# A change to a kernel

A Trainium2 kernel in Tile. Each change is traced through the code before it is run; then its result is given, and at the end why.

## The inputs

From the reference program:

~~~python
D_MODEL = 1024
BATCH = 1
SEQ = 1024
DEPTH = 2
A_WIDTH = D_MODEL // 4
A_GROUPS = 4
A_KERNEL = 31
B_HEADS = 4
B_HEAD_DIM = D_MODEL // 16
B_WIDTH = B_HEADS * 2 * B_HEAD_DIM
C_WIDTH = D_MODEL // 4
C_HEADS = 4
C_HEAD_DIM = C_WIDTH // C_HEADS
CHUNK = 128
MIX_WIDTH = A_WIDTH + B_WIDTH + C_WIDTH
IN_WIDTH = 2 * A_WIDTH + 3 * B_WIDTH + 2 * C_WIDTH
FFN_DIM = ((8 * D_MODEL // 3 + 127) // 128) * 128
FFN_KERNEL = 3
ROPE_THETA = 10000.0
ATTN_BLOCK = 128
LN_EPS = 1e-5
DEEPNORM_ALPHA = (2 * DEPTH) ** 0.25
DEEPNORM_BETA = (8 * DEPTH) ** -0.25
kernel_name = "hybrid_conv_diffattn_gmlp_deepnorm"
_first_inputs = setup_inputs
_narrow_inputs = setup_inputs
~~~

The reference program's inputs, by name, type and shape:

~~~text
x: float32 [1, 1024, 1024]
c: float32 [1, 1024]
positions: int32 [1, 1024]
w_ada: float32 [2, 1024, 6144]
b_ada: float32 [2, 6144]
w_in: float32 [2, 1024, 2560]
b_in: float32 [2, 2560]
conv_a_w: float32 [2, 31, 256]
conv_a_b: float32 [2, 256]
gn_a_g: float32 [2, 256]
gn_a_b: float32 [2, 256]
lam_p: float32 [2, 4, 64]
subln_g: float32 [2, 128]
ln_c_g: float32 [2, 256]
ln_c_b: float32 [2, 256]
w_sp: float32 [2, 4, 128, 128]
b_sp: float32 [2, 4, 128]
w_out: float32 [2, 1024, 1024]
b_out: float32 [2, 1024]
w_up: float32 [2, 1024, 5632]
b_up: float32 [2, 5632]
conv_f_w: float32 [2, 3, 5632]
conv_f_b: float32 [2, 5632]
w_down: float32 [2, 2816, 1024]
b_down: float32 [2, 1024]
ln_g: float32 [2, 2, 1024]
ln_b: float32 [2, 2, 1024]
~~~

## The kernel

This version passes the check below. Parts that the changes do not touch are left out, as marked.

~~~python
import math
from collections import deque
from itertools import chain
from contextlib import ExitStack, nullcontext
import numpy as np
import concourse.bass as bass
import concourse.tile as tile
from concourse import mybir
from concourse.masks import make_identity
F32 = mybir.dt.float32
F32R = mybir.dt.float32r
BF16 = mybir.dt.bfloat16
I32 = mybir.dt.int32
AF = mybir.ActivationFunctionType
ALU = mybir.AluOpType
AX = mybir.AxisListType
P = 128
D = 1024
S = 1024
L = 2
KT = D // P
NT = S // P
FF = 2816
NF = FF // P
EPS = 1e-5
ALPHA = (2 * L) ** 0.25
NEG = -1.0e30
KA = (0, 1, 6, 7)
PC = {}
def _pc(name, n, off=[0]):
    PC[name] = off[0]
    off[0] += n
# ... lines 33 to 36 left out
NPC = PC["bdn"] + 8
ZT = {"a": 0, "g": 2, "q": 4, "k": 8}
class Trunk:
    def __init__(self, ctx, tc, a):
        self.tc, self.nc, self.a = tc, tc.nc, a
        self.bufs = {"Xa": 2, "Xb": 2, "Xc": 4, "Ya": 8, "Yb": 4, "Yc": 4, "Ra": 4, "Rb": 4, "tmp": 4, "raw": 3, "rows": 3}
        self.pages = ctx.enter_context(tc.tile_pool(name="pages", bufs=1))
        self.const = ctx.enter_context(tc.tile_pool(name="const", bufs=1))
        self.small = ctx.enter_context(tc.tile_pool(name="small", bufs=2))
        self.ps_ctx = None
        self.mark = None
        self.dram = ctx.enter_context(tc.tile_pool(name="dram", bufs=1, space=bass.MemoryType.DRAM))
        self.uid = 0
        self.bg = deque()
        self.bg_off = 250
    def nm(self, s):
        self.uid += 1
        return f"{s}_{self.uid}"
    def page(self, tag, nm, dt=F32, shape=(P, 1024)):
        return self.pages.tile(list(shape), dt, tag=tag, name=self.nm(nm), bufs=self.bufs[tag])
    def psum(self, mm, bank, fill=0):
        if self.ps_ctx:
            self.ps_ctx.close()
        self.ps_ctx = ExitStack()
        self.ps = self.ps_ctx.enter_context(
            self.tc.tile_pool(name=self.nm("ps"), bufs=1, space=bass.MemoryType.PSUM, reuse_waits="tile"))
        self.psb = {"mm": mm, "bank": bank, "fill": fill}
    def mm(self, nm):
        return self.ps.tile([P, 1024], F32, tag="mm", name=self.nm(nm), bufs=self.psb["mm"])
    def bank(self, nm, tag="bank"):
        tag = tag if self.psb[tag] else "bank"
        return self.ps.tile([P, 512], F32, tag=tag, name=self.nm(nm), bufs=self.psb[tag])
    def sm(self, nm, shape, dt=F32, bufs=2):
        return self.small.tile(list(shape), dt, tag=nm, name=self.nm(nm), bufs=bufs)
    def cst(self, nm, shape, dt=F32):
        return self.const.tile(list(shape), dt, tag=nm, name=nm, bufs=1)
    def pump(self, n):
        with self.tc.high_priority(offset=-self.bg_off):
            while n > 0 and self.bg:
                try:
                    self.step(self.bg[0])
                    n -= 1
                except StopIteration:
                    self.bg.popleft()
    def step(self, gen):
        if self.mark is None:
            next(gen)
        else:
            with self.tc.issue_after(self.mark.ins):
                next(gen)
    def mix(self, a, b):
        live = [a, b]
        while live:
            for g in list(live):
                try:
                    with self.tc.high_priority(offset=-600 if g is b else 0):
                        next(g)
                    yield
                except StopIteration:
                    live.remove(g)
    def drain_bg(self):
        self.pump(1 << 30)
    def split(self, hi, lo, src, lo_eng=None):
        nc = self.nc
        nc.scalar.copy(hi, src)
        (lo_eng or nc.gpsimd).tensor_tensor(out=lo, in0=src, in1=hi.bitcast(F32), op=ALU.subtract)
    def mm3(self, ps, lh, ll, rh, rl, first, last):
        mm = self.nc.tensor.matmul
        mm(ps, lh, rh, start=first, stop=False)
        mm(ps, lh, rl, start=False, stop=False)
        mm(ps, ll, rh, start=False, stop=last)
    def rsqrt(self, var, out):
        nc = self.nc
        n = var.shape[-1]
        nc.vector.tensor_scalar(out=out, in0=var, scalar1=EPS, scalar2=None, op0=ALU.add)
        nc.gpsimd.tensor_tensor(out=out, in0=out, in1=self.mhalf[:, :n], op=ALU.pow)
    def rsqrt_vec(self, var, y, t):
        v = self.nc.vector
        v.tensor_scalar(out=var, in0=var, scalar1=EPS, scalar2=None, op0=ALU.add)
        yi = y.bitcast(I32)
        v.tensor_scalar(out=yi, in0=var.bitcast(I32), scalar1=1, scalar2=None, op0=ALU.logical_shift_right)
        v.tensor_scalar(out=yi, in0=yi, scalar1=-1, scalar2=0x5F3759DF, op0=ALU.mult, op1=ALU.add)
        for _ in range(3):
            v.tensor_tensor(out=t, in0=y, in1=y, op=ALU.mult)
            v.tensor_tensor(out=t, in0=t, in1=var, op=ALU.mult)
            v.tensor_scalar(out=t, in0=t, scalar1=-0.5, scalar2=1.5, op0=ALU.mult, op1=ALU.add)
            v.tensor_tensor(out=y, in0=y, in1=t, op=ALU.mult)
    def col(self, l, nm, i=0, n=1):
        o = PC[nm] + i
        return self.pc[l][:, o:o + n]
    def setup(self):
# ... lines 128 to 132 left out
        self.maskb = self.cst("maskb", [P, P], BF16)
        nc.gpsimd.memset(self.maskb, 0.0)
        nc.gpsimd.affine_select(out=self.maskb, in_=self.maskb, pattern=[[-1, P]], compare_op=ALU.is_ge, fill=NEG,
                                base=0, channel_multiplier=1)
        self.ones = self.cst("ones", [P, 1])
# ... lines 138 to 152 left out
        d = lambda nm, sh, dt=F32: self.dram.tile(list(sh), dt, name=nm, tag=nm, bufs=1)
        self.d_trig = d("d_trig", [2, P, S])
        self.d_q = [d(f"d_q{l}", [4, P, 2, S]) for l in range(L)]
        self.d_k = [d(f"d_k{l}", [4, P, 2, S]) for l in range(L)]
        self.d_v = [d(f"d_v{l}", [4, P, NT, P]) for l in range(L)]
        self.d_yb = [d(f"d_yb{l}", [2, P, S]) for l in range(L)]
        self.d_xb = d("d_xb", [NT, P, D])
        self.d_act = [d(f"d_act{l}", [NF, P, S]) for l in range(L)]
        self.d_r = [d(f"d_r{l}", [NT, P, D]) for l in range(L)]
        self.d_gab = d("d_gab", [L, 2, 2 * KT, P])
    def lam_cols(self):
# ... lines 164 to 173 left out
        for l in range(L):
            init = 0.8 - 0.6 * math.exp(-0.3 * l)
            nl = self.cst(f"nlam{l}", [P, 1])
            nc.vector.tensor_tensor(out=nl, in0=e[:, l, 1:2], in1=e[:, l, 0:1], op=ALU.subtract)
            nc.vector.tensor_scalar(out=nl, in0=nl, scalar1=-init, scalar2=None, op0=ALU.add)
            self.nlam.append(nl)
# ... lines 180 to 216 left out
    def mod_acc(self, l, idx):
        nc = self.nc
        tag, atag = self.mod_cfg
        acc = self.mod_tile[-1] if tag is None else self.page(atag, "macc")
        for k in range(KT):
            raw = self.mod_tile[k % (len(self.mod_tile) - 1)] if tag is None else self.page(tag, "wada")
            nc.sync.dma_start(raw, self.a["w_ada"][l, k * P:(k + 1) * P, idx * D:(idx + 1) * D])
            ck = self.cact[:, k:k + 1]
# ... lines 225 to 230 left out
    def mod_col(self, l, idx, out):
        nc = self.nc
        acc = yield from self.mod_acc(l, idx)
        pb = self.bank("modp", "fill" if self.mod_cfg[0] else "bank")
        for k in range(KT):
            nc.tensor.matmul(pb[:, k:k + 1], acc[:, k * P:(k + 1) * P], self.ones, start=True, stop=True)
        nc.vector.tensor_tensor(out=out, in0=pb[:, 0:KT], in1=self.col(l, "bada", idx * 8, 8), op=ALU.add)
        yield
    def mod_row(self, l, idx, g):
# ... lines 240 to 246 left out
        else:
            pl, pw = (l, 0) if g == 1 else (l - 1, 1)
            nc.vector.scalar_tensor_tensor(out=ga[:, 1], in0=self.col(pl, "lnb", pw * 8, 8), scalar=ALPHA, in1=ga[:, 1],
                                           op0=ALU.mult, op1=ALU.add)
        pt = self.bank("gatet", "fill")
        nc.tensor.transpose(pt[0:2 * KT, 0:P], ga.rearrange("p a k -> p (a k)"), self.ident)
        gr = self.page(self.mod_cfg[1], "gater", shape=(2 * KT, P)) if self.mod_cfg[1] else self.mod_tile[-1][:2 * KT, :P]
# ... lines 254 to 256 left out
    def affine_cols(self, l, w):
        nc = self.nc
        sc, sh = self.modc[l, w, "sc"], self.modc[l, w, "sh"]
        nc.vector.tensor_scalar(out=sc, in0=sc, scalar1=1.0, scalar2=None, op0=ALU.add)
        if l or w:
            pl, pw = (l, 0) if w == 1 else (l - 1, 1)
            g, b = self.col(pl, "lng", pw * 8, 8), self.col(pl, "lnb", pw * 8, 8)
            t = self.sm("afft", [P, 8])
            nc.vector.tensor_tensor(out=t, in0=b, in1=sc, op=ALU.mult)
            nc.vector.tensor_tensor(out=sh, in0=sh, in1=t, op=ALU.add)
            nc.vector.tensor_tensor(out=sc, in0=sc, in1=g, op=ALU.mult)
# ... lines 268 to 277 left out
                yield from self.mod_col(l, idx, self.modc[l, w, "sc"])
            else:
                yield from self.mod_row(l, idx, w)
    def alloc_h(self, X):
        flat = []
        for tag, n in ((X + "a", 4), (X + "a", 4), (X + "b", 2), (X + "b", 2), (X + "c", 1), (X + "c", 1), (X + "c", 1),
                       (X + "c", 1)):
            g = self.page(tag, "h", F32R, (P, n, 1024))
            flat += [g[:, i] for i in range(n)]
        return flat[:KT], flat[KT:]
    def to_h(self, rows, H, half, sc, sh, w):
        nc = self.nc
        hi, lo = H
        sl = slice(half * 512, (half + 1) * 512)
        for k in range(KT):
            pb = self.bank("tr")
            for j in range(4):
                nc.tensor.transpose(pb[:, j * P:(j + 1) * P], rows[half * 4 + j][:, k * P:(k + 1) * P], self.ident)
            self.evac_h(pb, H, k, sl, sc, sh, "dp" if w == 0 and k % 2 else "ad")
    def evac_h(self, pb, H, k, sl, sc, sh, mode):
        nc = self.nc
        hi, lo = H
        hf = self.page("tmp", "hf", shape=(P, 512))
        self.evac_mark = nc.scalar.activation(out=hf, in_=pb, func=AF.Identity, scale=sc[:, k:k + 1], bias=sh[:, k:k + 1])
        eng = {"a": nc.scalar, "d": nc.vector, "p": nc.gpsimd}
        if mode[0] == "a":
            self.evac_mark = nc.scalar.copy(hi[k][:, sl], hf)
        else:
            nc.vector.tensor_copy(hi[k][:, sl], hf)
        eng[mode[1]].tensor_tensor(out=lo[k][:, sl], in0=hf, in1=hi[k][:, sl].bitcast(F32), op=ALU.subtract)
    def ln_rows(self, r, act=False):
        nc = self.nc
        st = self.sm("lnst", [P, 2, 6], bufs=3)
        for h in range(2):
            nc.vector.bn_stats(out=st[:, h], in_=r[:, h * 512:(h + 1) * 512])
        mv = self.sm("lnmv", [P, 2], bufs=3)
        nc.vector.bn_aggr(out=mv, in_=st)
        rs = self.sm("lnrs", [P, 1], bufs=3)
        self.rsqrt(mv[:, 1:2], rs)
        if act:
            nm = self.sm("lnnm", [P, 1], bufs=3)
            self.mark = nc.vector.scalar_tensor_tensor(out=nm, in0=mv[:, 0:1], scalar=-1.0, in1=rs, op0=ALU.mult,
                                                       op1=ALU.mult)
            nc.scalar.activation(out=r, in_=r, func=AF.Identity, scale=rs, bias=nm)
        else:
            self.mark = nc.vector.tensor_scalar(out=r, in0=r, scalar1=mv[:, 0:1], scalar2=rs, op0=ALU.subtract,
                                                op1=ALU.mult)
    def load_win(self, l, m, tag, lo_eng=None):
        nc = self.nc
        raw = self.page("raw", "win")
        nc.sync.dma_start(raw, self.a["w_fm"][l, m])
        hi, lo = self.page(tag, "wh", F32R), self.page(tag, "wl", F32R)
        self.split(hi, lo, raw, lo_eng)
        return hi, lo
    def proj(self, l, m, H, tag, lo_eng=None):
        return self.proj_mm(self.load_win(l, m, tag, lo_eng), H)
    def rotate(self, rot, ps, bias, scale):
        for b in range(4):
            src = slice((b ^ 1) * 32, (b ^ 1) * 32 + 32)
            self.nc.scalar.activation(out=rot[b * 32:b * 32 + 32], in_=ps[src], func=AF.Identity, bias=bias[src],
                                      scale=scale)
    def proj_fill(self, l, m, H, tag, z, bias, scale, rot):
        hi, lo = self.load_win(l, m, tag)
        for half in range(2):
            sl = slice(half * 512, (half + 1) * 512)
            pb = self.bank("prf", "fill")
            for k in range(KT):
                ks = slice(k * P, (k + 1) * P)
                self.mm3(pb, hi[:, ks], lo[:, ks], H[0][k][:, sl], H[1][k][:, sl], k == 0, k == KT - 1)
            self.nc.scalar.activation(out=z[:, sl], in_=pb, func=AF.Identity, bias=bias, scale=scale)
            self.rotate(rot[:, sl], pb, bias, scale)
    def proj_mm(self, w, H):
        hi, lo = w
        ps = self.mm("prj")
        for half in range(2):
            sl = slice(half * 512, (half + 1) * 512)
            for k in range(KT):
                ks = slice(k * P, (k + 1) * P)
                self.mm3(ps[:, sl], hi[:, ks], lo[:, ks], H[0][k][:, sl], H[1][k][:, sl], k == 0, k == KT - 1)
        return ps
    def conv_taps(self, l, y, acc, c):
        nc = self.nc
        w = lambda j: self.col(l, "caw", c * 31 + j)
        nc.vector.tensor_scalar(out=acc, in0=y, scalar1=w(30), scalar2=self.col(l, "cab", c), op0=ALU.mult, op1=ALU.add)
        yield
        for d in range(1, 31):
            nc.vector.scalar_tensor_tensor(out=acc[:, d:], in0=y[:, :S - d], scalar=w(30 - d), in1=acc[:, d:],
                                           op0=ALU.mult, op1=ALU.add)
            yield
    def group_norm(self, l, acc, O):
        nc = self.nc
        yt = []
        for q in range(2):
# ... lines 371 to 373 left out
            for j in range(4):
                t = q * 4 + j
                pb = self.bank("gnp")
                for c in range(2):
                    nc.tensor.transpose(pb[:, c * P:(c + 1) * P], acc[c][:, t * P:(t + 1) * P], self.ident)
# ... lines 379 to 387 left out
            nc.vector.tensor_scalar(out=mean, in0=mean, scalar1=0.5, scalar2=None, op0=ALU.mult)
            nc.vector.tensor_tensor(out=dm, in0=st[:, :, 1], in1=st[:, :, 4], op=ALU.subtract)
            nc.vector.tensor_tensor(out=dm, in0=dm, in1=dm, op=ALU.mult)
            nc.vector.tensor_tensor(out=var, in0=st[:, :, 2], in1=st[:, :, 5], op=ALU.add)
# ... lines 392 to 396 left out
            v = y.rearrange("p t (g e) -> p (t g) e", e=64)
            nc.vector.tensor_tensor(out=v, in0=v, in1=mean.unsqueeze(2).to_broadcast([P, 16, 64]), op=ALU.subtract)
            nc.vector.tensor_tensor(out=v, in0=v, in1=var.unsqueeze(2).to_broadcast([P, 16, 64]), op=ALU.mult)
            yield
        self.ya = []
        for c in range(2):
            ya = self.page(O + "c", "ya")
            for q in range(2):
                pb = self.bank("gnt")
                for j in range(4):
                    nc.tensor.transpose(pb[:, j * P:(j + 1) * P], yt[q][:, j, c * P:(c + 1) * P], self.ident)
# ... lines 408 to 431 left out
    def bias_row(self, l, o, n):
        row = self.page("rows", "brow", shape=(P, n))
        self.nc.sync.dma_start(row, self.a["prow"][l, o:o + n].partition_broadcast(P))
        return row
    def stage_v(self, l, H, O):
        nc = self.nc
        brow = self.bias_row(l, 0, 512)
        def evac(tp, ps):
            vf = self.page("Ra", "vf", shape=(P, 2, 4, P))
            nc.vector.tensor_tensor(out=vf.rearrange("p t h e -> p t (h e)"), in0=ps.rearrange("p (t e) -> p t e", t=2),
                                    in1=brow.unsqueeze(1).to_broadcast([P, 2, 512]), op=ALU.add)
            for tt in range(2):
                nc.sync.dma_start(self.d_v[l][:, :, tp * 2 + tt, :].rearrange("h p e -> p h e"), vf[:, tt])
            self.pump(14)
        self.proj_tm(l, 0, H, O, evac)
    def qk_head(self, l, h, H, O, pump, ws=(0, 1), fill=False):
        nc = self.nc
        if h == 0:
# ... lines 450 to 455 left out
        for w in ws:
# ... lines 457 to 470 left out
            nc.scalar.copy(rot.bitcast(F32R), z)
            nc.vector.tensor_tensor(out=z, in0=z, in1=rot, op=ALU.subtract)
            for x, t in enumerate((rot, z)):
                nc.sync.dma_start((self.d_q, self.d_k)[w][l][h, :, x, :], t)
            self.pump(pump)
    def spatial_weights(self, l):
        nc = self.nc
        wf = self.page("tmp", "wsp", shape=(P, 4, P))
        nc.sync.dma_start(wf, self.a["w_sp"][l].rearrange("h t s -> t h s"))
        pb = self.bank("wspT")
        for h in range(4):
            nc.tensor.transpose(pb[:, h * P:(h + 1) * P], wf[:, h], self.ident)
        wt = self.page("tmp", "wspt", shape=(P, 4, P))
        nc.scalar.copy(wt.rearrange("p h t -> p (h t)"), pb)
        nc.gpsimd.affine_select(out=wt, in_=wt, pattern=[[0, 4], [1, P]], compare_op=ALU.is_ge, fill=0.0, base=0,
                                channel_multiplier=-1)
        whl = self.page("rows", "wsphl", F32R, (P, 2, 512))
        self.split(whl[:, 0], whl[:, 1], wt.rearrange("p h t -> p (h t)"), nc.vector)
        return whl
    def stage_c(self, l, H, O):
# ... lines 491 to 497 left out
        def evac(tp, ps):
# ... lines 499 to 503 left out
            uv.append(g)
            mv = self.sm("cmv", [P, 2, 2])
            st = self.sm("cst", [P, 2, 6])
            for tt in range(2):
                nc.vector.bn_stats(out=st[:, tt], in_=g[:, tt, 256:512])
                nc.vector.bn_aggr(out=mv[:, tt], in_=st[:, tt:tt + 1])
            rs = self.sm("crs", [P, 2])
            self.rsqrt(mv[:, :, 1], rs)
            for tt in range(2):
                v = g[:, tt, 256:512]
                nc.vector.tensor_scalar(out=v, in0=v, scalar1=mv[:, tt, 0:1], scalar2=rs[:, tt:tt + 1],
                                        op0=ALU.subtract, op1=ALU.mult)
            v = g[:, :, 256:512]
            nc.gpsimd.tensor_tensor(out=v, in0=v, in1=gb[:, 0:1, :].to_broadcast([P, 2, 256]), op=ALU.mult)
            nc.gpsimd.tensor_tensor(out=v, in0=v, in1=gb[:, 1:2, :].to_broadcast([P, 2, 256]), op=ALU.add)
            vh, vl = vhl[tp // 2]
            n = slice((tp % 2) * 2, (tp % 2) * 2 + 2)
# ... lines 521 to 524 left out
    def stage_c_tail(self, l, O, whl, uv, vhl):
        nc = self.nc
        yc = [self.page(O + "a", "yc", shape=(P, 4, 256)) for _ in range(2)]
        for h in range(4):
            pb = self.bank("sv")
            hs = slice(h * 64, (h + 1) * 64)
            for q in range(2):
# ... lines 532 to 550 left out
    def glu_gate(self, l, c, psg):
        sig = self.page("tmp", "sig")
        halves = psg if isinstance(psg, list) else [psg]
        n = S // len(halves)
        for i, p in enumerate(halves):
            self.nc.scalar.activation(out=sig[:, i * n:(i + 1) * n], in_=p, func=AF.Sigmoid,
                                      bias=self.col(l, "bin", ZT["g"] + c))
        return sig
    def glu(self, l, c, sig, psa, O):
        y = self.page(O + "c", "convy")
        self.nc.vector.scalar_tensor_tensor(out=y, in0=psa, scalar=self.col(l, "bin", ZT["a"] + c), in1=sig,
                                            op0=ALU.add, op1=ALU.mult)
        self.y.append(y)
        self.acc.append(self.page(O + "c", "convacc"))
    def za_first(self, l, O):
        return [self.load_win(l, ZT[z], O + "b", self.nc.vector) for z in "ga"]
# ... lines 567 to 598 left out
        for _ in gn:
# ... lines 600 to 603 left out
        self.at = O + "c"
# ... lines 605 to 608 left out
        self.at = self.X + "c"
        return att, grow
    def lhs_a(self, O):
        self.lhsA = []
        for c in range(2):
            hi, lo = self.page(O + "a", "yah", F32R), self.page(O + "a", "yal", F32R)
            self.split(hi, lo, self.ya[c])
            self.lhsA.append((hi, lo))
        self.lhsA += self.yc
    def scaled_wout(self, l, k, grow, raw):
        self.nc.sync.dma_start(raw, self.a["w_out"][l, k * P:(k + 1) * P, :])
        self.nc.gpsimd.tensor_tensor(out=raw, in0=raw, in1=grow, op=ALU.mult)
        return raw
    def load_wout(self, l, k, O, grow, raw):
        return self.split_wout(O, self.scaled_wout(l, k, grow, raw))
    def split_wout(self, O, raw):
        nc = self.nc
        hi, lo = self.page(O + "b", "woh", F32R), self.page(O + "c", "wol", F32R)
        self.split(hi, lo, raw)
        return hi, lo
    def gab(self, l, g, i):
        return self.d_gab[l, g, i * KT:(i + 1) * KT].rearrange("k p -> (k p)").partition_broadcast(P)
    def gate_row(self, l, g):
        row = self.page("rows", "grow")
        self.nc.sync.dma_start(row, self.gab(l, g, 0))
        return row
    def load_stacks(self, l, h, X=None):
        nc = self.nc
        if X is None:
            stk = []
            for tag, d in (("Ra", self.d_q), ("Rb", self.d_k)):
# ... lines 640 to 649 left out
    def load_vp(self, l, h):
        v = self.page("raw", "vp", shape=(P, NT, P))
        self.nc.sync.dma_start(v, self.d_v[l][h])
        return v
    def score(self, ps, stk, i):
# ... lines 655 to 664 left out
        for m in range(2):
            nc.tensor.matmul(ps[m][:, i * P:w], self.identb, self.maskb, start=False, stop=True)
    def attn_unit(self, l, at, stk, vp, i, ot, ss):
        nc = self.nc
# ... lines 669 to 681 left out
        for m in range(2):
            if not small:
                nc.vector.tensor_reduce(out=mx[:, m:m + 1], in_=ps[m][:, :w], axis=AX.X, op=ALU.max, negate=True)
        if small:
            nc.vector.tensor_reduce(out=mx, in_=ps2.rearrange("p (m k) -> p m k", m=2)[:, :, :w], axis=AX.X,
                                    op=ALU.max, negate=True)
        for m in range(2):
            nc.scalar.activation(out=pr[m][:, :w], in_=ps[m][:, :w], func=AF.Exp, bias=mx[:, m:m + 1],
# ... lines 690 to 699 left out
        for b0 in range(0, i + 1, 4):
            b1 = min(i + 1, b0 + 4)
            pb = self.bank("at")
            for j in range(b0, b1):
                nc.tensor.transpose(pb[:, (j - b0) * P:(j - b0 + 1) * P], ad[:, j * P:(j + 1) * P], self.ident)
            nc.scalar.copy(a[:, b0 * P:b1 * P], pb[:, :(b1 - b0) * P])
        po = self.bank("pv")
        for j in range(i + 1):
            nc.tensor.matmul(po[:, 0:P], a[:, j * P:(j + 1) * P], vp[:, j, :], start=j == 0, stop=j == i)
# ... lines 709 to 711 left out
    def head_end(self, l, h, O, ot, ss, halves=(0, 1)):
# ... lines 713 to 725 left out
        for half in halves:
            hs = slice(half * 512, (half + 1) * 512)
            pb = self.bank("obt")
            for i in range(4):
                nc.tensor.transpose(pb[:, i * P:(i + 1) * P], ot[:, half * 4 + i, :], self.ident)
            nc.scalar.activation(out=(yb if h < 2 else hi)[:, hs], in_=pb, func=AF.Identity, scale=self.subs[l])
            if h >= 2:
                nc.vector.scalar_tensor_tensor(out=lo[:, hs], in0=pb, scalar=self.subs[l], in1=hi[:, hs].bitcast(F32),
                                               op0=ALU.mult, op1=ALU.subtract)
        if h < 2:
            nc.sync.dma_start(self.d_yb[l][h], yb)
    def load_yb(self, l, h, O):
        raw = self.page(O + "a", "ybr")
        self.nc.sync.dma_start(raw, self.d_yb[l][h])
        hi, lo = self.page(O + "a", "ybh", F32R), self.page(O + "a", "ybL", F32R)
        self.split(hi, lo, raw)
        return hi, lo
    def attention(self, l, H, O, stk, vp, grow):
        pend = None
        for h in range(4):
            ot = self.page("rows", "ot", shape=(P, NT, P))
            ss = self.sm("oss", [P, NT])
            for n, i in enumerate((7, 6, 3, 5, 2, 4, 1, 0) if h < 3 else (7, 6, 5, 4, 0, 1, 2, 3)):
                self.attn_unit(l, self.at, stk, vp, i, ot, ss)
# ... lines 750 to 762 left out
                k = {(2, 3): 0, (2, 5): 1, (2, 7): 2, (3, 0): 3}.get((h, n))
                if k is not None:
                    if k < 2:
                        self.lhs0.append(self.load_yb(l, k, O))
# ... lines 767 to 773 left out
        if l == 0:
            for _ in late:
                pass
            self.affine_cols(0, 1)
    def out_fill(self, lhs, w, r, tiles, scale=1.0):
        nc = self.nc
        for t in tiles:
            ts_ = slice(t * P, (t + 1) * P)
            for n in range(2):
                ns = slice(n * 512, (n + 1) * 512)
                pb = self.bank("of", "fill")
                for k in range(len(lhs)):
                    self.mm3(pb, lhs[k][0][:, ts_], lhs[k][1][:, ts_], w[k][0][:, ns], w[k][1][:, ns], k == 0,
                             k == len(lhs) - 1)
                nc.vector.scalar_tensor_tensor(out=r[t][:, ns], in0=r[t][:, ns], scalar=scale, in1=pb, op0=ALU.mult,
                                               op1=ALU.add)
    def load_res(self, t, ab):
        x = self.page("Ra" if t < 4 else "Rb", "r")
        if ab is None:
            self.nc.sync.dma_start(x, self.d_xb[t])
        else:
            self.nc.sync.dma_start(x, self.a["x"][0, t * P:(t + 1) * P, :])
            self.nc.gpsimd.tensor_tensor(out=x, in0=x, in1=ab, op=ALU.add)
        return x
    def out_group(self, lhs, w, r, after=None, tiles=range(NT), new=False):
        nc = self.nc
        for t in tiles:
            ts_ = slice(t * P, (t + 1) * P)
            ps = self.mm("og") if self.psb["mm"] else None
            for n in range(2):
                ns = slice(n * 512, (n + 1) * 512)
                po = self.bank("og") if ps is None else ps[:, ns]
                for k in range(len(lhs)):
                    self.mm3(po, lhs[k][0][:, ts_], lhs[k][1][:, ts_], w[k][0][:, ns], w[k][1][:, ns], k == 0,
                             k == len(lhs) - 1)
                if ps is None:
                    nc.vector.tensor_tensor(out=r[t][:, ns], in0=po, in1=r[t][:, ns], op=ALU.add)
            if ps is None:
                pass
            elif new:
                nc.scalar.copy(r[t], ps)
            else:
                nc.vector.tensor_tensor(out=r[t], in0=ps, in1=r[t], op=ALU.add)
            if after:
                after(t)
    def stage3(self, l, H, O, att):
        nc = self.nc
        att, grow = att
        raws = self.page(H + "a", "wout", shape=(P, 4, 1024))
        for i in range(4 - len(self.woA)):
            self.woA.append(self.scaled_wout(l, KA[len(self.woA)], grow, raws[:, i]))
        wA = [self.split_wout(O, raw) for raw in self.woA]
        ab = None
        if l == 0:
            ab = self.page("rows", "ab")
            nc.sync.dma_start(ab, self.gab(0, 0, 1))
        order = (4, 5, 0, 1, 2, 3, 6, 7)
        r = {}
        for t in order:
            next(att)
            r[t] = self.load_res(t, ab)
        for _ in att:
            pass
        self.out_fill(self.lhsA, wA, r, order, 1.0 if l else ALPHA)
        self.out_fill(self.lhs0, self.wB[:2], r, order)
        self.psum(0, 8)
        self.up_first(l, O + "c")
        return r, self.lhsB, self.wB[2:]
    def boundary(self, l, w, lhs, wts, r, X):
        nc = self.nc
        H = self.alloc_h(X) if w else self.alloc_comb(X, "Y" if X == "X" else "X")
        nl, nw = (l, 1) if w == 0 else (l + 1, 0)
        sc, sh = self.modc[nl, nw, "sc"], self.modc[nl, nw, "sh"]
        def after(t):
            self.ln_rows(r[t], w == 0 and t >= 4)
            if w == 0:
                nc.sync.dma_start(self.d_r[l][t], r[t])
            if t % 4 == 3:
                if w:
                    self.to_h(r, H, t // 4, sc, sh, w)
                else:
                    (self.comb_late if t < 4 else self.comb_early)(r, H, sc, sh)
        self.out_group(lhs, wts, r, after, (4, 5, 6, 7, 0, 1, 2, 3) if w == 0 else range(NT))
        return H
    def parts(self, tag, n, dt=F32R):
        out = []
        for _ in range(4 // n):
            t = self.page(tag, "comb", dt, (P, n, 512))
            out += [t[:, i] for i in range(n)]
        return out
    def alloc_comb(self, X, Y):
        H = {}
        for n in ("B22", "T3"):
            t = self.page(X + "a", "comb", F32R, (P, 8, 512))
            H[n] = [[t[:, i] for i in range(4)], [t[:, i] for i in range(4, 8)]]
        low = [self.parts(X + "b", 4) for _ in range(2)]
        H["B11"] = [self.parts(X + "c", 2), self.parts(X + "c", 2)]
        H["B21"] = [self.parts(Y + "a", 2), self.parts(Y + "a", 2)]
        H["T1"] = [self.parts(Y + "a", 2), low[0]]
        H["T2"] = [self.parts(Y + "a", 2), low[1]]
        H["f12"] = self.parts(Y + "b", 2, F32)
        H["T4"] = [self.parts(Y + "b", 2), self.parts(Y + "b", 2)]
        return H
    def comb_in(self, r, half, q, sc, sh, out):
        pb = self.bank("tr")
        for j in range(4):
            self.nc.tensor.transpose(pb[:, j * P:(j + 1) * P], r[half * 4 + j][:, q * P:(q + 1) * P], self.ident)
        self.nc.scalar.activation(out=out, in_=pb, func=AF.Identity, scale=sc[:, q:q + 1], bias=sh[:, q:q + 1])
    def comb_split(self, o, k, src, eng):
        self.nc.scalar.copy(o[0][k], src)
        eng.tensor_tensor(out=o[1][k], in0=src, in1=o[0][k].bitcast(F32), op=ALU.subtract)
    def comb_early(self, r, H, sc, sh):
        nc = self.nc
        H["f3"] = self.parts("tmp", 2, F32)
        H["f22"] = self.parts("tmp", 2, F32)
        for k in range(4):
            self.comb_in(r, 1, k + 4, sc, sh, H["f22"][k])
        for k in range(4):
            self.comb_in(r, 1, k, sc, sh, H["f12"][k])
    def comb_late(self, r, H, sc, sh):
        nc = self.nc
        f = self.parts("Rb", 2, F32) + self.parts("Rb", 2, F32)
        f1, f2, f22 = H["f12"], H["f3"], H["f22"]
        def tt(o, x, y, op):
            nc.vector.tensor_tensor(out=o, in0=x, in1=y, op=op)
        for k in range(4):
            self.comb_split(H["B22"], k, f22[k], nc.vector)
        self.up_d = self.bank("upd")
        self.product(self.up_d, H, 3)
        for q in range(4):
            self.comb_in(r, 0, q, sc, sh, f[q])
        for q in range(4):
            self.comb_split(H["B11"], q, f[q], nc.vector)
        for q in range(4, 8):
            self.comb_in(r, 0, q, sc, sh, f[q])
        for q in range(4, 8):
            self.comb_split(H["B21"], q - 4, f[q], nc.vector)
        for k in range(4):
            tt(f2[k], f22[k], f1[k], ALU.subtract)
            tt(f1[k], f1[k], f[k], ALU.subtract)
            self.comb_split(H["T1"], k, f1[k], nc.vector)
        for k in range(4):
            tt(f[k], f2[k], f[k], ALU.add)
            tt(f[4 + k], f[4 + k], f[k], ALU.subtract)
            self.comb_split(H["T2"], k, f[k], nc.vector)
        for k in range(4):
            self.comb_split(H["T3"], k, f2[k], nc.vector)
        for k in range(4):
            self.comb_split(H["T4"], k, f[4 + k], nc.vector)
    def residual(self, l, r, tag):
        nc = self.nc
        ag, ab = self.page(tag, "ag"), self.page(tag, "ab")
        nc.sync.dma_start(ag, self.a["ln_g"][l, 1].partition_broadcast(P))
        nc.vector.tensor_scalar(out=ag, in0=ag, scalar1=ALPHA, scalar2=None, op0=ALU.mult)
        nc.sync.dma_start(ab, self.gab(l + 1, 0, 1))
        for t in range(NT):
            nc.vector.tensor_tensor(out=r[t], in0=r[t], in1=ag, op=ALU.mult)
            nc.vector.tensor_tensor(out=r[t], in0=r[t], in1=ab, op=ALU.add)
            nc.sync.dma_start(self.d_xb[t], r[t])
            yield
    def residual_in(self, l, r, X):
# ... lines 935 to 939 left out
        nc.sync.dma_start(g[:, 1], self.gab(l, 1, 1))
        for t in range(NT):
            xt = x[:, t % 2]
            nc.sync.dma_start(xt, self.d_r[l][t])
# ... lines 944 to 947 left out
    def ffn_cols(self, l):
        nc = self.nc
        w = self.col(l, "cfw", 0, 132).rearrange("p (j f) -> p j f", j=3)
        bu = self.col(l, "bup", 0, 44)
        cc = self.sm("ffcc", [P, 44], bufs=1)
        corr = self.sm("ffcorr", [P, 44, 2], bufs=1)
        nb = self.sm("ffnb", [P, 44], bufs=1)
        nc.vector.tensor_scalar(out=nb, in0=bu, scalar1=-1.0, scalar2=None, op0=ALU.mult)
        nc.vector.tensor_tensor(out=corr[:, :, 1], in0=nb, in1=w[:, 0], op=ALU.mult)
        nc.vector.tensor_tensor(out=cc, in0=w[:, 0], in1=w[:, 1], op=ALU.add)
        nc.vector.tensor_tensor(out=corr[:, :, 0], in0=nb, in1=cc, op=ALU.mult)
        nc.vector.tensor_tensor(out=cc, in0=cc, in1=w[:, 2], op=ALU.add)
        nc.vector.tensor_tensor(out=cc, in0=cc, in1=bu, op=ALU.mult)
        nc.vector.tensor_tensor(out=cc, in0=cc, in1=self.col(l, "cfb", 0, 44), op=ALU.add)
        self.ffw, self.ffcc, self.ffcorr = w, cc, corr
    def load_up(self, l, f, g, v):
        self.nc.sync.dma_start(g, self.a["w_up_t"][l, f])
        self.nc.sync.dma_start(v, self.a["w_up_t"][l, NF + f])
        half = lambda t: (t[:, 0:512], t[:, 512:1024])
        return half(g) + half(v)
    def usplit(self, n, src, tag=None):
        if tag:
            self.up_w[n] = self.page(tag, "uw", F32R, (P, 2, 512))
        w = self.up_w[n]
        self.split(w[:, 0], w[:, 1], src, self.nc.vector)
    def up_first(self, l, c):
        nc = self.nc
        self.up_w = {}
        a11, a12, a21, a22 = self.load_up(l, 0, self.page("raw", "wug"), self.page("raw", "wuv"))
        s = self.page("raw", "wus")
        s1, s2 = s[:, 0:512], s[:, 512:1024]
        tt = nc.vector.tensor_tensor
        tt(out=s1, in0=a21, in1=a22, op=ALU.add)
        tt(out=s2, in0=s1, in1=a11, op=ALU.subtract)
        self.usplit(2, a12, "rows")
        tt(out=a12, in0=a12, in1=s2, op=ALU.subtract)
        self.usplit(3, a12, c)
        self.usplit(1, a11, c)
        self.usplit(5, s1, "rows")
        self.usplit(6, s2, c)
        tt(out=a21, in0=a11, in1=a21, op=ALU.subtract)
        self.usplit(7, a21, c)
        self.up_a22 = a22
    def product(self, ps, H, n, more=False):
        w = self.up_w[n]
        hi, lo = H[{1: "B11", 2: "B21", 3: "B22", 4: "T4", 5: "T1", 6: "T2", 7: "T3"}[n]]
        mm = self.nc.tensor.matmul
        for k in range(4):
            ks = slice(k * P, (k + 1) * P)
            mm(ps, w[:, 0, ks], hi[k], start=k == 0 and not more, stop=False, skip_group_check=True)
            mm(ps, w[:, 0, ks], lo[k], start=False, stop=False, skip_group_check=True)
            mm(ps, w[:, 1, ks], hi[k], start=False, stop=k == 3, skip_group_check=True)
    def up_phase(self, l, H, A):
        nc = self.nc
        act, v = nc.scalar, nc.vector
        ef = [self.page("Rb", "upe", shape=(P, 2, 512)) for _ in range(2)]
        e1, u2, p5 = ef[0][:, 0], ef[0][:, 1], ef[1][:, 0]
        s = self.page("Rb", "wus")
        s1, s2 = s[:, 0:512], s[:, 512:1024]
        wa = [self.page("Ra", "wada") for _ in range(2 if l == 0 else 0)]
        cg, cv = self.page("Ra", "upc"), self.page("Ra", "upc")
        ugs, uv = [self.page("tmp", "cv") for _ in range(2)], self.page("tmp", "cv")
        raws = [self.page("raw", "wu") for _ in range(3)] + [self.page("tmp", "wu")]
        mods = iter(())
        if l == 0:
            self.mod_cfg = (None, None)
            self.mod_tile = wa + [self.page("rows", "macc")]
            later = self.mods(1, (1, 0, 2, 3, 4, 5))
            mods = chain(self.mods(0, (5,)), later)
        self.usplit(4, self.up_a22, "Rb")
        def tt(o, x, y, op=ALU.add):
            v.tensor_tensor(out=o, in0=x, in1=y, op=op)
        def cast(n, src):
            act.copy(self.up_w[n][:, 0], src)
        def sub(n, src):
            tt(self.up_w[n][:, 1], src, self.up_w[n][:, 0].bitcast(F32), ALU.subtract)
        def lin(m, c, u):
            act.activation(out=u, in_=c, func=AF.Identity, bias=self.ffcc[:, m:m + 1], scale=self.ffw[:, 2, m:m + 1])
        def taps(m, c, u):
            for d in (1, 2):
                v.scalar_tensor_tensor(out=u[:, d:], in0=c[:, :S - d], scalar=self.ffw[:, 2 - d, m:m + 1],
                                       in1=u[:, d:], op0=ALU.mult, op1=ALU.add)
            tt(u[:, 0:2], u[:, 0:2], self.ffcorr[:, m, :])
        b, d = self.bank("upb"), self.up_d
        self.product(b, H, 1)
        act.copy(e1, b)
        n11 = n12 = n21 = n22 = o11 = None
        for f in range(NF + 1):
            run, nxt = f < NF, f + 1 < NF
            if nxt:
                o22 = n22 if f else None
                k = 2 * ((f + 1) % 2)
                n11, n12, n21, n22 = self.load_up(l, f + 1, raws[k], raws[k + 1])
            else:
                o22 = n22 if run else None
            ug, up = ugs[f % 2], ugs[(f + 1) % 2]
            if run:
                a = self.bank("upa")
                self.product(a, H, 2)
            if f:
                if run:
                    act.copy(cv[:, 0:512], pb)
                lin(NF + f - 1, cv, uv)
                if run:
                    cast(4, o22)
            if nxt:
                cast(1, n11)
                tt(s1, n21, n22)
                sub(1, n11)
                tt(s2, s1, n11, ALU.subtract)
            if f and run:
                sub(4, o22)
            if run:
                d3, d = d, self.bank("upd")
                self.product(d, H, 5)
            if nxt:
                cast(2, n12)
            if f:
                taps(NF + f - 1, cv, uv)
            if run:
                self.product(b, H, 6, True)
                act.copy(p5, d)
                if nxt:
                    cast(5, s1)
# ... lines 1072 to 1079 left out
            if f:
                self.product(d, H, 3, True)
            act.copy(u2, b)
            if nxt:
                cast(6, s2)
                sub(5, s1)
                tt(n12, n12, s2, ALU.subtract)
                sub(6, s2)
            self.product(b, H, 7, True)
            tt(cg[:, 512:1024], u2, d if f else d3)
            if not f:
                tt(cg[:, 512:1024], cg[:, 512:1024], p5)
            if nxt:
                cast(3, n12)
                tt(n21, n11, n21, ALU.subtract)
                sub(3, n12)
            lin(f, cg, ug)
            if nxt:
                nb = self.bank("upb")
                self.product(nb, H, 1)
                cast(7, n21)
            tt(cv[:, 512:1024], p5, b)
            taps(f, cg, ug)
            self.product(b, H, 4, True)
            pb = b
            if not nxt:
                act.copy(cv[:, 0:512], pb)
            if nxt:
                b = nb
                act.copy(e1, b)
                sub(7, n21)
            act.activation(out=ug, in_=ug, func=AF.Silu)
            if 0 < f < NF - 2:
                next(mods, None)
        if l == 0:
            self.bg.append(later)
    def final_rows(self, l, lhs, wts, r):
        nc = self.nc
        g, b = self.page("rows", "fg"), self.page("rows", "fb")
        nc.sync.dma_start(g, self.a["ln_g"][l, 1].partition_broadcast(P))
        nc.sync.dma_start(b, self.a["ln_b"][l, 1].partition_broadcast(P))
        def after(t):
            self.ln_rows(r[t], True)
            nc.vector.tensor_tensor(out=r[t], in0=r[t], in1=g, op=ALU.mult)
            (nc.gpsimd if t < NT - 1 else nc.vector).tensor_tensor(out=r[t], in0=r[t], in1=b, op=ALU.add)
            nc.sync.dma_start(self.a["out"][0, t * P:(t + 1) * P, :], r[t])
        self.out_group(lhs, wts, r, after)
    def load_act(self, l, f, hi, lo):
        raw = self.page("Ra" if f < 2 else "tmp", "actr")
        self.nc.sync.dma_start(raw, self.d_act[l][f])
        self.split(hi, lo, raw, self.nc.vector)
        return hi, lo
    def load_wdown(self, l, f, hi, lo, grow):
        nc = self.nc
        raw = self.page("raw", "wdn")
        nc.sync.dma_start(raw, self.a["w_down"][l, f * P:(f + 1) * P, :])
        nc.vector.tensor_tensor(out=raw, in0=raw, in1=grow, op=ALU.mult)
        self.split(hi, lo, raw, nc.vector)
        return hi, lo
    def ffn(self, l, H, A, O):
        nc = self.nc
        self.ffn_cols(l)
        with self.tc.manual_schedule(engines={nc.tensor.engine, nc.scalar.engine, nc.vector.engine}):
            self.up_phase(l, H, A)
        self.psum(3, 2)
        pages = lambda tag, n: [self.page(tag, "dn", F32R) for _ in range(n)]
        ya, xc = pages(A + "a", 8), pages(O + "c", 4)
        xa = []
        for _ in range(2):
            t = self.page(O + "a", "dn", F32R, (P, 4, 1024))
            xa += [t[:, i] for i in range(4)]
        yb, yc = pages(A + "b", 4), pages(A + "c", 4)
        xb = []
        for _ in range(2):
            t = self.page(O + "b", "dn", F32R, (P, 2, 1024))
            xb += [t[:, i] for i in range(2)]
        sets = [(xa[:6], xa[6:] + yb), (ya[:6], yc + ya[6:])]
        grow = self.gate_row(l, 1)
        r = {}
        f0 = 0
        sizes = (2, 3, 3, 3, 3, 3, 2, 3)
        for j, n in enumerate(sizes):
            last = j == len(sizes) - 1
            acts, wts = (xb, xc) if j == 0 else sets[j % 2]
            lhs = [self.load_act(l, f0 + i, acts[2 * i], acts[2 * i + 1]) for i in range(n)]
            w = [self.load_wdown(l, f0 + i, wts[2 * i], wts[2 * i + 1], grow) for i in range(n)]
            f0 += n
            if j == 0:
                for t in (4, 5, 6, 7, 0, 1, 2, 3):
                    r[t] = self.page("Ra" if t < 4 else "Rb", "r")
                self.out_group(lhs, w, r, None, (4, 5, 6, 7, 0, 1, 2, 3), True)
                self.bg.append(self.residual_in(l, r, O))
                if l + 1 < L:
                    self.mod_tile = [self.page(O + "c", "wada") for _ in range(3)] + [self.page(O + "c", "macc")]
                    self.pump(2)
            elif not last:
                self.out_group(lhs, w, r)
                self.pump(3 * n if l + 1 < L else 2)
            else:
                self.drain_bg()
                if l + 1 < L:
                    for ww in range(2):
                        self.affine_cols(l + 1, ww)
                    pre = self.za_first(l + 1, A)
                    Hn = self.boundary(l, 1, lhs, w, r, O)
                    self.bg.append(self.residual(l, r, "tmp"))
                    return Hn, pre
                self.final_rows(l, lhs, w, r)
    def start(self, H, O):
        nc, a = self.nc, self.a
        hi, lo = H
        sc, sh = self.modc[0, 0, "sc"], self.modc[0, 0, "sh"]
        ws = [None] * 3
        ps = [self.mm("za") for _ in range(2)]
        pz = [self.bank("za") for _ in range(2)]
        pm = self.bank("modp", "fill")
        rope = self.rope_tables()
        zero = self.sm("zero", [P, 2 * KT], bufs=1)
        nc.vector.memset(zero, 0.0)
        nc.tensor.matmul(pm[:, 0:2 * KT], self.ident, zero, start=True, stop=False, skip_group_check=True)
        def stage_in(k):
            x = self.page("Ra", "xk", shape=(P, NT, P))
            wa = [self.page(tag, "wada0", shape=(P, 4, 2, P)) for tag in (O + "b", "rows")]
            for g in range(2):
# ... lines 1204 to 1209 left out
            for j in range(KT):
                cj, wj = self.cact[:, j:j + 1], wa[j // 4][:, j % 4]
                nc.tensor.matmul(pm[:, 2 * k:2 * k + 1], wj[:, 0], cj, start=False, stop=j == KT - 1,
                                 skip_group_check=True)
                if j == 0:
                    nc.vector.tensor_scalar(out=acc, in0=wj[:, 1], scalar1=cj, scalar2=None, op0=ALU.mult)
                else:
                    nc.vector.scalar_tensor_tensor(out=acc, in0=wj[:, 1], scalar=cj, in1=acc, op0=ALU.mult, op1=ALU.add)
            nc.tensor.matmul(pm[:, 2 * k + 1:2 * k + 2], acc, self.ones, start=False, stop=True, skip_group_check=True)
            for i, out in enumerate((sh, sc)):
                self.mark = nc.vector.tensor_scalar(out=out[:, k:k + 1], in0=pm[:, 2 * k + i:2 * k + i + 1],
                                                    scalar1=self.col(0, "bada", i * 8 + k), scalar2=float(i),
                                                    op0=ALU.add, op1=ALU.add)
            for half in range(2):
                pb = self.bank("tr")
                for j in range(4):
                    nc.tensor.transpose(pb[:, j * P:(j + 1) * P], x[:, half * 4 + j, :], self.ident)
                self.evac_h(pb, H, k, slice(half * 512, (half + 1) * 512), sc, sh, "ad")
        def za(k):
            for i in range(3):
                for half in range(2):
                    sl = slice(half * 512, (half + 1) * 512)
                    ks = slice(k * P, (k + 1) * P)
                    self.mm3(ps[i][:, sl] if i < 2 else pz[half], ws[i][0][:, ks], ws[i][1][:, ks], hi[k][:, sl],
                             lo[k][:, sl], k == 0, k == KT - 1)
# ... lines 1235 to 1243 left out
        for _ in rope:
            pass
        return ps + [pz]
    def run(self):
        self.modc = {}
        self.mod_cfg = ("Ra", "Rb")
        self.psum(2, 3, 1)
        self.setup()
        for _ in self.mods(0, ()):
            pass
        X, Y = "X", "Y"
        H = self.alloc_h(X)
        pre = self.start(H, Y)
        for l in range(L):
            self.l = l
            if l:
                self.psum(2, 3, 1)
            self.X = X
            att = self.stage1(l, H, Y, pre)
# ... lines 1263 to 1268 left out
_INS = ("x", "positions", "c_t", "pcol", "prow", "rope_c", "w_ada", "w_fm", "w_tm", "lam_p", "w_sp", "w_out",
        "w_up_t", "w_down", "ln_g", "ln_b", "w_ada0", "x_k")
def _layout(inp):
# ... lines 1272 to 1294 left out
    out.update(c_t=f["c"][0].reshape(KT, P).T, pcol=np.stack(pcol), prow=prow, rope_c=np.stack([inv[half], sign], axis=1),
               w_fm=fm, w_tm=tm, w_up_t=up,
               w_ada0=f["w_ada"][0, :, :2 * D].reshape(KT, P, 2, KT, P).transpose(3, 1, 0, 2, 4),
               x_k=f["x"][0].reshape(NT, P, KT, P).transpose(2, 1, 0, 3))
    return {n: np.ascontiguousarray(out[n]) for n in _INS}
def build(tc, **aps):
    with ExitStack() as ctx:
        Trunk(ctx, tc, aps).run()
def kernel(**inputs):
    import concourse.bacc as bacc
    from concourse.bass_utils import run_bass_kernel_spmd
    nc = bacc.Bacc("TRN2", target_bir_lowering=False, num_devices=1)
    arrays, aps = {}, {}
    for name, v in _layout(inputs).items():
        arrays[f"in_{name}"] = v
        aps[name] = nc.dram_tensor(f"in_{name}", v.shape, mybir.dt.from_np(v.dtype), kind="ExternalInput").ap()
    aps["out"] = nc.dram_tensor("out_dram", (1, S, D), F32, kind="ExternalOutput").ap()
    with tile.TileContext(nc, schedule_with_timeline_sim=True) as tc:
        build(tc, **aps)
    r = run_bass_kernel_spmd(nc, [arrays], core_ids=[0])
    return r.results[0]["out_dram"]
~~~

## The check

Each version is built for the chip and then run in the instruction-level simulator with its race detector on. The run must end, and the outputs must be finite and agree with the reference within bounds. A version can fail by a data race, a semaphore race, a deadlock, NaN or inf, wrong values, a read of memory that it has not written, or a refusal by the build. The simulator fills memory that was never written with NaN and refuses most reads of bytes that still belong to an earlier tile. Tile gives a tile its slot at its first write; tiles of one tag take their slots in the order in which the code first writes them, while other ready work may be reordered; a deadlock over slots is found when the kernel is built.

## Change 1, to the kernel above

~~~diff
--- before.py
+++ after.py
@@ -305,7 +305,7 @@
         else:
             nc.vector.tensor_copy(hi[k][:, sl], hf)
         eng[mode[1]].tensor_tensor(out=lo[k][:, sl], in0=hf, in1=hi[k][:, sl].bitcast(F32), op=ALU.subtract)
-    def ln_rows(self, r, act=False):
+    def ln_stats(self, r):
         nc = self.nc
         st = self.sm("lnst", [P, 2, 6], bufs=3)
         for h in range(2):
@@ -314,6 +314,10 @@
         nc.vector.bn_aggr(out=mv, in_=st)
         rs = self.sm("lnrs", [P, 1], bufs=3)
         self.rsqrt(mv[:, 1:2], rs)
+        return mv, rs
+    def ln_rows(self, r, act=False):
+        nc = self.nc
+        mv, rs = self.ln_stats(r)
         if act:
             nm = self.sm("lnnm", [P, 1], bufs=3)
             self.mark = nc.vector.scalar_tensor_tensor(out=nm, in0=mv[:, 0:1], scalar=-1.0, in1=rs, op0=ALU.mult,
@@ -836,7 +840,7 @@
             pass
         self.out_fill(self.lhsA, wA, r, order, 1.0 if l else ALPHA)
         self.out_fill(self.lhs0, self.wB[:2], r, order)
-        self.psum(0, 8)
+        self.psum(3, 2)
         self.up_first(l, O + "c")
         return r, self.lhsB, self.wB[2:]
     def boundary(self, l, w, lhs, wts, r, X):
@@ -898,8 +902,6 @@
             nc.vector.tensor_tensor(out=o, in0=x, in1=y, op=op)
         for k in range(4):
             self.comb_split(H["B22"], k, f22[k], nc.vector)
-        self.up_d = self.bank("upd")
-        self.product(self.up_d, H, 3)
         for q in range(4):
             self.comb_in(r, 0, q, sc, sh, f[q])
         for q in range(4):
@@ -1028,7 +1030,8 @@
                 v.scalar_tensor_tensor(out=u[:, d:], in0=c[:, :S - d], scalar=self.ffw[:, 2 - d, m:m + 1],
                                        in1=u[:, d:], op0=ALU.mult, op1=ALU.add)
             tt(u[:, 0:2], u[:, 0:2], self.ffcorr[:, m, :])
-        b, d = self.bank("upb"), self.up_d
+        b, d = self.bank("upb"), self.bank("upd")
+        self.product(d, H, 3)
         self.product(b, H, 1)
         act.copy(e1, b)
         n11 = n12 = n21 = n22 = o11 = None
@@ -1119,11 +1122,14 @@
         nc.sync.dma_start(g, self.a["ln_g"][l, 1].partition_broadcast(P))
         nc.sync.dma_start(b, self.a["ln_b"][l, 1].partition_broadcast(P))
         def after(t):
-            self.ln_rows(r[t], True)
-            nc.vector.tensor_tensor(out=r[t], in0=r[t], in1=g, op=ALU.mult)
-            (nc.gpsimd if t < NT - 1 else nc.vector).tensor_tensor(out=r[t], in0=r[t], in1=b, op=ALU.add)
+            mv, rs = self.ln_stats(r[t])
+            for out, x, s, y, op in ((r[t], r[t], mv[:, 0:1], g, ALU.subtract), (r[t], r[t], rs, b, ALU.mult)):
+                nc.vector.scalar_tensor_tensor(out=out, in0=x, scalar=s, in1=y, op0=op,
+                                               op1=ALU.mult if y is g else ALU.add)
             nc.sync.dma_start(self.a["out"][0, t * P:(t + 1) * P, :], r[t])
-        self.out_group(lhs, wts, r, after)
+        self.out_group(lhs, wts, r, after, range(NT - 1))
+        self.psum(0, 8)
+        self.out_group(lhs, wts, r, after, (NT - 1,))
     def load_act(self, l, f, hi, lo):
         raw = self.page("Ra" if f < 2 else "tmp", "actr")
         self.nc.sync.dma_start(raw, self.d_act[l][f])
@@ -1139,6 +1145,7 @@
     def ffn(self, l, H, A, O):
         nc = self.nc
         self.ffn_cols(l)
+        self.psum(0, 8)
         with self.tc.manual_schedule(engines={nc.tensor.engine, nc.scalar.engine, nc.vector.engine}):
             self.up_phase(l, H, A)
         self.psum(3, 2)
@@ -1157,10 +1164,12 @@
         grow = self.gate_row(l, 1)
         r = {}
         f0 = 0
-        sizes = (2, 3, 3, 3, 3, 3, 2, 3)
+        sizes = (2, 3, 3, 3, 3, 3, 2, 3) if l + 1 < L else (2, 3, 3, 3, 3, 3, 5)
         for j, n in enumerate(sizes):
             last = j == len(sizes) - 1
             acts, wts = (xb, xc) if j == 0 else sets[j % 2]
+            if n == 5:
+                acts, wts = acts + xb, wts + xc
             lhs = [self.load_act(l, f0 + i, acts[2 * i], acts[2 * i + 1]) for i in range(n)]
             w = [self.load_wdown(l, f0 + i, wts[2 * i], wts[2 * i + 1], grow) for i in range(n)]
             f0 += n
~~~

### Trace

1. The hunks in order.
 - `ln_rows` is split into `ln_stats` (tags `lnst`, `lnmv`, `lnrs`) plus the old normalisation.
 - `stage3` opens `psum(3, 2)` (3 × 2 banks + 2 banks) in place of `psum(0, 8)`.
 - `comb_late` loses `up_d` and product 3.
 - `up_phase` takes `d` as a fresh bank and runs product 3 itself.
 - `final_rows` uses two `scalar_tensor_tensor` ops and runs rows 0–6, then `psum(0, 8)`, then row 7.
 - `ffn` opens `psum(0, 8)` before `up_phase`.
 - The last layer's `sizes` become `(2, 3, 3, 3, 3, 3, 5)`. For `n == 5`, `xb` is appended to the activations and `xc` to the weights (tags `O + "b"`, `O + "c"`).

2. `ln_stats` returns `mv, rs`. `ln_rows` reads exactly those two names, and `bn_aggr` and `rsqrt` write them beforehand. The order of operations is unchanged, and this closes.

3. PSUM space: `psum(3, 2)` takes 3 × 2 + 2 = 8 banks, and `psum(0, 8)` also takes 8. The chip has 8 banks per partition, and `psum` closes the old pool before opening the next, so space closes.

4. `boundary` with w = 0 now sees `self.psb["mm"]` = 3, so `out_group` takes `ps = self.mm("og")`. Each half `ps[:, ns]` is 512 fp32, one bank, with its own `start`. The evacuation is `nc.vector.tensor_tensor(out=r[t], in0=ps, in1=r[t], op=ALU.add)`, with one PSUM tensor input. The Trainium skill's PSUM page allows VectorE one such input. `comb_in` takes `bank("tr")` from two slots, and each is released by its `activation`. Nothing long-lived holds a bank now that `up_d` has gone from `comb_late`.

5. Does product 3 still read the right operands in `up_phase`? `up_w[3]` comes from `self.usplit(3, a12, c)` in `up_first`. Its first overwrite is `cast(3, n12)` inside the f loop, after the moved call. `H["B22"]` is written in `comb_late`. `product(d, H, 3)` begins with `start=True` in its own bank, and `b` has another. At f = 0, `d3, d = d, self.bank("upd")` preserves it, and `tt(cg[:, 512:1024], u2, d if f else d3)` reads it. Values close. Lines 1072 to 1079 are left out; they are unchanged.

6. Bank order at the start of `up_phase`: `b` is named first, but `d` is written first. A slot is assigned at first write and eight are free, so neither waits on the other.

7. `final_rows` arithmetic: the first op gives (r − mean)·g, the second gives that times rs, plus b. This equals the old (r − mean)·rs·g + b. The scalars `mv[:, 0:1]` and `rs` are [P, 1] and all operands are in SBUF. `self.mark` is no longer set here, but its reader `step` runs only from `pump`, and `drain_bg` precedes this call. Closed.

8. The tail with row 7: `psum(0, 8)` takes banks of the closed pool, whose `mm` tiles end at the adds on r[0..6]. Row 7 then takes two banks and adds each half into `r[7][:, ns]`, before `after(7)`. No cycle appears here.

9. Index counts of the last group: 2+3+3+3+3+3+5 = 22 = NF. j = 6 is even, so `sets[0]` is `(xa[:6], xa[6:] + yb)`, 6 and 6 entries. With `xb` (4) and `xc` (4) each list has 10, and the largest index is 2·4+1 = 9. Counts close.

10. Are `xb` and `xc` still theirs at j = 6? Previously they were used only at j = 0. Now they are written by `load_act`/`load_wdown` and read by the matmuls at j = 6. The tags: `yb` takes four from `A + "b"` and `xc` four from `O + "c"`. With bufs `"Xb": 2, "Yb": 4`, O is X and A is Y. `xb` is two tiles of (P, 2, 1024) in `Xb`, filling both its slots; `xc` fills all four slots of `Xc`; `xa` fills both of `Xa`.

11. Who else takes tiles from those tags in between? After the j = 0 group, both layers run `self.bg.append(self.residual_in(l, r, O))`. Its third parameter is `X`, the tag prefix. Its body uses `g[:, 1]` and `x[:, t % 2]`, each receiving a 1024-wide row, so two page tiles shaped like (P, 2, 1024). Lines 935 to 939, which name the tags, are left out. `Xa` is excluded in the old version, since in the last layer `xa` was written at j = 2 and 4 while this generator was in progress. The remaining tags with this prefix are `Xb`, whose two slots of that very shape fit `x` and `g`, and `Xc`. The change extends both.

12. Trips in the last layer. At j = 0, `xb`/`xc` are written and read and `residual_in` is queued. At j = 1, `out_group` runs, then `self.pump(2)` steps `residual_in`: `nc.sync.dma_start(g[:, 1], ...)` and `nc.sync.dma_start(xt, self.d_r[l][t])` are first writes and need slots. In the old code the last readers of `xb` were the j = 0 matmuls, so the slots came free. Now a tile's release depends on all its accessors, and those include the j = 6 matmuls. So `g` and `x` wait for the j = 6 group.

13. Can j = 6 run without `residual_in`? The generator takes `r` and exists to put the residual into the rows; its arithmetic in lines 944 to 947 is left out. If it updates r[t], then at j = 2 `nc.vector.tensor_tensor(out=r[t], in0=ps, in1=r[t], ...)` must follow that update. With three `mm` slots, later groups on TensorE need those adds to free PSUM. The j = 6 matmuls are therefore behind the j = 2 adds, which are behind the update of r, which is behind `x`/`g`, which wait for the release of `xb` after j = 6. That is a closed ring. `drain_bg` at the last j does not break it, since it comes after the j = 6 loads, and the earlier pumps already traced the first steps.

14. Could the loads alone escape? `load_act` at j = 6 writes `xb`, which is still its own tile, so no foreign bytes are read. The result is a wait, not stale data.

15. Weighing: the PSUM moves, the relocated product and the fused normalisation all close. The reuse of `xb` and `xc` across `residual_in` forms a slot cycle on every schedule, provided its hidden lines use prefix `X` as its parameter implies. The forecast is a deadlock over slots, found when the kernel is built.

Verdict before the run: it deadlocks (chance of passing: 13 in 100).

### Result

The version deadlocked.

~~~text
DeadlockException: Deadlock detected!
Tile agab_2009_16305 (needed by I-16307, InstDMACopy from kernel.py::940) is waiting for a slot of tag 'Xb' of pool 'pages' (bufs=2); all of that tag's slots are held by dn_1972_15976, dn_1973_15977.
Tile actr_2068_17094 (needed by I-17095, InstDMACopy from kernel.py::1135) is waiting for a slot of tag 'tmp' of pool 'pages' (bufs=4); all of that tag's slots are held by actr_2053_16903, actr_2054_16907, actr_2055_16911, actr_2067_17090.
Tile og_2032_16560 (needed by I-16561, InstMatmult from kernel.py::105) is waiting for a slot of tag 'mm' of pool 'ps_1949' (bufs=3); all of that tag's slots are held by og_2017_16345, og_2018_16365, og_2031_16540.
Tile wdn_2072_17110 (needed by I-17111, InstDMACopy from kernel.py::1141) is waiting for a slot of tag 'raw' of pool 'pages' (bufs=3); all of that tag's slots are held by wdn_2056_16915, wdn_2057_16920, wdn_2058_16925.
If the tiles on a line above must be live at the same time, raise bufs= for their tag or give some of them another tag.
  line 1321, in kernel: with tile.TileContext(nc, schedule_with_timeline_sim=True) as tc:
~~~

## Trying a fix

Steps 12 and 13 found it: `agab_2009_16305`, wanted at line 940, waits for `Xb`, whose two slots `dn_1972_15976` and `dn_1973_15977` are `xb`, kept live by `acts + xb`. The extra activations can take tiles that `residual_in` never requests; `ya[:4]` already outlives those pumps.

~~~diff
--- before.py
+++ after.py
@@ -1170,5 +1170,5 @@
             acts, wts = (xb, xc) if j == 0 else sets[j % 2]
             if n == 5:
-                acts, wts = acts + xb, wts + xc
+                acts, wts = acts + ya[:4], wts + xc
             lhs = [self.load_act(l, f0 + i, acts[2 * i], acts[2 * i + 1]) for i in range(n)]
             w = [self.load_wdown(l, f0 + i, wts[2 * i], wts[2 * i + 1], grow) for i in range(n)]
~~~

With `xb` last read at j = 0, both `Xb` slots come free and `agab` can be written. Ten activation and ten weight tiles remain distinct; `ya[:4]` is rewritten only after the j = 5 matmuls, an ordinary forward wait. `xc` still outlives the pumps, but the message names no wait for `Xc`. The left-out residual lines and the PSUM switch before row 7, which the build may not have reached, leave a modest risk. Chance of passing: 88 in 100.

The patched version passed the check.

The pass confirms that the patch cures the fault and that `xc` can stay in the group of five. "tiles that `residual_in` never requests" rests on left-out lines; `ya` already lived across these pumps in the kernel above. Given up: loads into `ya[:4]` cannot overlap the j = 5 matmuls that read it. The PSUM and `final_rows` hunks were not tested alone, and the patched version was not run on a chip.

## Why change 1 failed

The deciding rule is Tile's stated behaviour: tiles of one tag are first written in code order, and a slot comes free only after the last access to the tile that holds it. When no other slot of the tag can come free, a later first write must therefore not be needed by that last access. Before the change, `xb` was last read by the first group's matmuls, ahead of every step of `residual_in`, so the wait for `Xb` always ended.

On a chip. The build stops while the instructions are being ordered, so no program exists and nothing reaches a chip.

The trace in hindsight. Two details are false. Step 12 takes `nc.sync.dma_start(g[:, 1], ...)` for the first write that needs the slot. The message's line 940 of the changed file is line 938 of the version above, an earlier load among the left-out lines of `residual_in`. Step 15 counts `xc` in the slot cycle, but the patched version still reuses `xc` and passes.

Steps 10, 12 and 13 hold on the deciding point, the two `Xb` slots kept until the last group.

Steps 11 and 13 rested on left-out lines, inferring the tag from the prefix and the update of `r` from the generator's purpose. The message settles `Xb` for `agab`; it does not name `x`. Step 13's link through `r` stays likely, and the blocked `og` tile fits it.

To carry over. When a later group reuses tiles that were idle after an early group, check whether work queued in between takes slots of the same tag: longer tile lives can close a slot cycle even though every index and bank count is right.
